# A change to a kernel

A Trainium2 kernel in raw Bass. Each change is traced through the code before it is run; then its result is given, and at the end why.

## The inputs

From the reference program:

~~~python
D_MODEL = 1024
BATCH = 1
SEQ = 512
DEPTH = 1
DEC_BATCH = 8
DEC_SEQ = 1
PAST_LEN = 4096
PAGE_SIZE = 128
N_META = 16
D_MIX = 2 * D_MODEL
SSD_WIDTH = D_MODEL // 1
SSD_HEAD_DIM = 64
SSD_HEADS = SSD_WIDTH // SSD_HEAD_DIM
SSD_GROUPS = 2
SSD_HPG = SSD_HEADS // SSD_GROUPS
SSD_STATE = 128
SSD_CONV = 4
SSD_CHUNK = 128
SSD_CONV_DIM = SSD_WIDTH + 2 * SSD_GROUPS * SSD_STATE
S5_WIDTH = D_MIX - SSD_WIDTH
S5_GROUP_CH = 16
S5_GROUPS = S5_WIDTH // S5_GROUP_CH
S5_STATE = 64
IN_COLS = SSD_WIDTH + SSD_CONV_DIM + SSD_HEADS + S5_WIDTH
MOE_GROUPS = 4
MOE_EPG = 8
MOE_EXPERTS = MOE_GROUPS * MOE_EPG
MOE_TOP_K = 2
MOE_D_FF = 512
EPS = 1e-6
kernel_name = 'hymba_ssd_s5_hiermoe_step'
~~~

The reference program's inputs, by name, type and shape:

~~~text
x_prompt: float32 [1, 512, 1024]
x_sample: float32 [8, 1, 1024]
state_ssd_conv: float32 [1, 8, 3, 1536]
state_ssd_ssm: float32 [1, 8, 16, 64, 128]
state_s5_re: float32 [1, 8, 64, 64]
state_s5_im: float32 [1, 8, 64, 64]
meta_tokens: float32 [16, 1024]
norm_mix: float32 [1, 1024]
w_in: float32 [1, 1024, 3600]
conv_w: float32 [1, 4, 1536]
conv_b: float32 [1, 1536]
dt_bias: float32 [1, 16]
a_log: float32 [1, 16]
d_ssd: float32 [1, 16]
ssd_norm: float32 [1, 1024]
s5_a_re: float32 [1, 64, 64]
s5_a_im: float32 [1, 64, 64]
s5_log_dt: float32 [1, 64]
s5_b_re: float32 [1, 64, 64, 16]
s5_b_im: float32 [1, 64, 64, 16]
s5_c_re: float32 [1, 64, 16, 64]
s5_c_im: float32 [1, 64, 16, 64]
s5_d: float32 [1, 64, 16]
w_glu: float32 [1, 1024, 1024]
b_glu: float32 [1, 1024]
s5_norm: float32 [1, 1024]
w_out: float32 [1, 2048, 1024]
norm_ffn: float32 [1, 1024]
router_coarse_w: float32 [1, 1024, 4]
router_coarse_b: float32 [1, 4]
router_fine_w: float32 [1, 4, 1024, 8]
router_fine_b: float32 [1, 4, 8]
w_gate: float32 [1, 32, 1024, 512]
w_up: float32 [1, 32, 1024, 512]
w_down: float32 [1, 32, 512, 1024]
norm_final: float32 [1024]
~~~

## The kernel

This version passes the check below. Parts that the changes do not touch are left out, as marked.

~~~python
from contextlib import ExitStack
import numpy as np
import concourse.bass as bass
from concourse import mybir
F32 = mybir.dt.float32
F32R = mybir.dt.float32r
BF16 = mybir.dt.bfloat16
I32 = mybir.dt.int32
ACT = mybir.ActivationFunctionType
ALU = mybir.AluOpType
AX = mybir.AxisListType
P = 128
D = 1024
KD = D // P
SEQ = 512
META = 16
NP_ = META + SEQ
NS = 8
N = NP_ + NS
SPLIT = 264
HALVES = ((0, SPLIT), (SPLIT, N))
TT = [(i * P, min(P, N - i * P)) for i in range(5)]
NT = N - META
HALF = NT // 2
HALVES_T = ((META, META + HALF), (META + HALF, N))
TR = [(i * P, min(P, NT - i * P)) for i in range(5)]
REST = TR[4][1]
CH = [(i * P, min(P, NP_ - i * P)) for i in range(5)]
EPS = 1e-6
HEADS, HD, NSTATE, CONV = 16, 64, 128, 4
XBC = 12
G5, C5, S5 = 64, 16, 64
J = 8
NC5 = NP_ // J
COL_S0 = NC5 + 1
COL_S7 = COL_S0 + NS
UC = COL_S7 + NS
WIN = 96
YC = COL_S7
E, EPG, EG, FF = 32, 8, 4, 512
T = 64
MAXT = E + (2 * NT) // (T + 1)
IDXC = 56
TURN = 19
RING = 2
LAST = (4, 0, 1, 2, 3)
WBUF = 3
BCW = 516
E_LOOP = E // WBUF
PF_GMIX, PF_CW, PF_CB, PF_D, PF_GSSD, PF_GS5, PF_BGLU, PF_ALOG, PF_N = 0, 8, 56, 68, 76, 84, 92, 100, 108
C_ID, C_TRI, C_SGN, C_M0, C_M1, C_VAL, C_TOK, C_IO, C_N = 0, 128, 256, 257, 258, 259, 264, 269, 333
MAGIC = 12582912.0
ABSENT = 4096.0
TWO_PI_HI, TWO_PI_MID = 6.28125, 0.0019340515136718750
TWO_PI_LO = 2 * np.pi - TWO_PI_HI - TWO_PI_MID
PI_F = 3.1415925
def build(nc, a):
    ctx = ExitStack()
    with ctx:
        def sb(name, shape, dt=F32):
            return ctx.enter_context(nc.sbuf_tensor("sb_" + name, shape, dt))
        def sem(name):
            return ctx.enter_context(nc.semaphore(name))
        def scratch(name, shape, dt=F32):
            return nc.dram_tensor(name, shape, dt, kind="Internal").ap()
        u_scr = scratch("u_scr", [D, N])
        y_scr = scratch("y_scr", [D, N])
        bc_scr = scratch("bc_scr", [NS, BCW])
        x_scr = scratch("x_scr", [NT, D])
        sum_scr = scratch("sum_scr", [NT, D])
        arena_at = -(-nc.sbuf_base // 32) * 32
        arena = sb("arena", [P, 47408])
        def rounded(name, off, *shape):
            return nc.alloc_sbuf_tensor_at("sb_" + name, [P, *shape], F32R, offset=arena_at + 4 * off)
        def part(off, *shape, p=(0, P)):
            n = int(np.prod(shape))
            v = arena[p[0]:p[1], off:off + n]
            if len(shape) == 1:
                return v
            names = "abcd"[:len(shape)]
            return v.rearrange(f"p ({' '.join(names)}) -> p {' '.join(names)}",
                               **{k: s for k, s in zip(names, shape)})
# ... lines 83 to 90 left out
        U = part(14944, 5328)
# ... lines 92 to 96 left out
        VT = [part(o, 32, J, C5) for o in (29488, 34352)]
# ... lines 98 to 107 left out
        def tv(i):
            return part(tmp + G5 * i, G5)
# ... lines 110 to 123 left out
        h0b = [part((30832 if i < 4 else 16176) + 1024 * i, 8, NSTATE) for i in range(NS)]
        smv = part(25392, 8, NSTATE)
        bcf = part(26416, NS * BCW)
        bcw = [part(26416 + BCW * i, BCW) for i in range(NS)]
        bcb = [part(26416 + BCW * i, 4, NSTATE) for i in range(NS)]
        yraw = part(14944, 8, N)
        yg = part(0, KD, N)
        sig = part(30832, KD, N)
        sq4, sqsum = part(8208, 4, NT), [part(44016 + NT * i, NT) for i in range(2)]
        root_b = [sqsum[0], part(9806, NT)]
        wo = [part(14944 + 1024 * i, KD, P) for i in range(3)]
        wo_lo, y_hi, y_lo = (
            [rounded(f"{name}{i}", off, KD, w) for i, off in enumerate(offs)] for name, w, offs in (
                ("wo_lo", P, (14944, 15968, 16992)),
                ("y_hi", N, (35632, 22448)), ("y_lo", N, (10656, 30832))))
        W_off = [35120, 22640, 10352]
        Wg = [part(o, KD, FF) for o in W_off]
        Wu = [part(o + 4096, KD, FF) for o in W_off]
        Wd = [part(o + 8192, 4, D) for o in W_off]
        Wd_to = [part(o + 8192, 2, 2 * D) for o in W_off]
        Wg_first = part(4096, KD, FF)
        xg = [part(1024 * i, D, p=(0, T)) for i in range(RING)]
        xst = part(8384, D, p=(0, T))
        xt = part(9408, KD, T)
        ht = part(9920, 2, P)
        Lt = part(9806, NT, p=(0, 36))
        first = xst
        root_of = part(10176, IDXC, p=(0, T))
        g8 = part(10344, KD)
        rt = [8192]
        def small(*shape):
            rt[0] += int(np.prod(shape))
            return part(rt[0] - int(np.prod(shape)), *shape)
        wr, gf, brow, iom = small(KD, 36), small(KD), small(36), small(E)
        lgt, rexp, pen = small(5, 36), small(5, EG), small(5, EG)
        O12, t64, masked = small(5, 2, E), small(5, 2, E), small(5, E)
        rank, hit = masked, t64.rearrange("p i k e -> p (i k e)")[:, 0:5 * E].rearrange("p (i e) -> p i e", e=E)
        cnt_e, incl = small(E), small(E + 1)
        oh0 = t64.rearrange("p i k e -> p i (k e)")
        slf, stf, below, around = small(5, 2), small(5, 2), small(5, 2), small(5, 2)
        Ob = small(5 * E // 2).bitcast(BF16).rearrange("p (i e) -> p i e", e=E)
        rm, m1, m2, r5, rdif, valt = (small(5) for _ in range(6))
        assert rt[0] <= 9806
        G = [part(10352 + 2048 * i, 2, D) for i in range(5)]
        gfin = part(20592, D)
        cst = sb("cst", [P, C_N])
        pf = sb("pf", [P, PF_N])
        ones = sb("ones", [P, P])
        kxf_at = -(-nc.sbuf_base // 32) * 32
        kxf = sb("kxf", [P, 2048 + 1024])
        hi_at = [rounded("wo_hi0", 18016, KD, P),
                 nc.alloc_sbuf_tensor_at("sb_wo_hi1", [P, KD, P], F32R, offset=kxf_at),
                 rounded("wo_hi2", 45088, KD, P)]
        hi_of = [o % 3 if o < 9 else (o + 1) % 2 for o in range(16)]
        wo_hi = [hi_at[i] for i in hi_of]
        Kx = kxf[:, 0:2048].rearrange("p (a j c) -> p a j c", a=16, j=J)
        dt_raw = kxf[0:HEADS, 2048:2048 + N]
        dK = sb("dK", [P, 16])
        Hs = kxf[:, 0:D].rearrange("p (h d) -> p h d", d=HD)
        x1 = [part(1024 * i, D) for i in range(4)] + [kxf[:, 0:D]]
        x1T = [part(19040 + NT * d, NT) for d in range(6)] + [kxf[:, D + NT * u:D + NT * u + NT] for u in range(2)]
        sqx = kxf[:, D + 2 * NT:D + 3 * NT]
        iomv = kxf[:, 2 * D + 608:2 * D + 608 + 5 * E].rearrange("p (i e) -> p i e", e=E)
        oh_row = kxf[:, D:D + 10 * T].rearrange("p (a t) -> p a t", t=T)
        oh_tile, oh_tok = (kxf[:, D + 10 * T + 10 * IDXC * i:D + 10 * T + 10 * IDXC * (i + 1)].rearrange(
            "p (a t) -> p a t", t=IDXC) for i in range(2))
        yo = [kxf[0:T, D + 1024 * u:D + 1024 * u + 1024] for u in range(2)]
        s5b = sb("s5b", [P, 14 * G5])
        Aj = s5b[:, 0:4 * G5].rearrange("p (o a g) -> p o a g", o=2, a=2)
        sst = s5b[:, 4 * G5:12 * G5].rearrange("p (b g) -> p b g", b=NS)
        rec = s5b[:, 12 * G5:14 * G5].rearrange("p (a g) -> p a g", a=2)
        sqx_sum = s5b[:, 0:NT]
        oh_root = s5b[:, 0:10 * IDXC].rearrange("p (a t) -> p a t", t=IDXC)
        sg, hh = (sst.rearrange("p b g -> p (b g)")[:, 256 * i:256 * i + 256] for i in range(2))
        ncp = sb("ncp", [P, XBC, CONV - 1])
# ... lines 199 to 209 left out
        ssum = sb("ssum", [P, 5])
        tok_of = sb("tok_of", [T, IDXC], I32)
        gate_of = sb("gate_of", [P, IDXC])
        idc = [sb(f"idc{i}", [T, 1], I32)[:] for i in range(RING)]
        rwc = [sb(f"rwc{i}", [T, 1], I32)[:] for i in range(2)]
        cum = sb("cum", [1, E + 1], I32)
        gate = sb("gate", [P, 2, 5])
        onb = sb("onb", [P, 2, P], BF16)
        ps = ctx.enter_context(nc.psum_tensor("ps", [P, 8, 512], F32))
        ident = cst[:, C_ID:C_ID + P]
        tri = cst[:, C_TRI:C_TRI + P]
        def bc(ap, axis, n):
            v = ap.unsqueeze(axis)
            return v.broadcast_to([*v.shape[:axis], n, *v.shape[axis + 1:]])
        ld_x = [sem(f"ld_x{i}") for i in range(2)]
        ld_const, ld_s5, ld_stk, ld_misc = sem("ld_const"), sem("ld_s5"), sem("ld_stk"), sem("ld_misc")
# ... lines 226 to 263 left out
        moe_ld, xs_sq, xs_st, xroot_done, x1t_mm, x1t_ev, lg_mm, sq_free = (
            sem(x) for x in ("moe_ld", "xs_sq", "xs_st", "xroot_done", "x1t_mm",
                             "x1t_ev", "lg_mm", "sq_free"))
# ... lines 267 to 272 left out
        idc_done, staged, xtr, xev, gmm, umm, silu, hr, htr, hev, dmm, yev = (sem(x) for x in (
            "idc_done", "staged", "xtr", "xev", "gmm", "umm", "silu", "hr", "htr", "hev", "dmm", "yev"))
        rwc_done, yst, yo_free = sem("rwc_done"), sem("yst"), sem("yo_free")
        sum_st = sem("sum_st")
# ... lines 277 to 281 left out
        def conv_tile(i):
            return 8 + i if i < 4 else i - 4
        def conv_dst(i):
            return xcB[:, i, :] if i < 4 else xcX[:, i - 4, :]
        NW = 36
        def wide_bank(w):
            return 0 if 20 <= w < 27 else 2 * (w % 2)
        def tile_bound(eng, i, least):
            return eng.value_load(cum[0:1, i], min_val=least, max_val=MAXT)
        block = ctx.enter_context(nc.Block())
        @block.sync
        def _(sp):
# ... lines 294 to 309 left out
            def ring_load(w):
                sp.wait_ge(wide_done, w - 2)
                src = a["wi"][w] if w < 28 else a["wglu"][w - 28]
                sp.dma_start(ring[w % 3], src.rearrange("p (k n) -> p k n", k=KD)).then_inc(ring_full[w % 3], 16)
# ... lines 314 to 318 left out
            def u_loads(half):
                for s in range(2):
                    sp.wait_ge(u_st[s], 32 * (half + 1))
                gs = slice(32 * half, 32 * half + 32)
                for j in range(J):
                    sp.dma_start(Ug[16 * j:16 * j + 16, gs, 0:NC5], usrc5[j][:, gs]).then_inc(u_ld[half], 16)
                sp.dma_start(Ug[0:16, gs, COL_S0:COL_S0 + NS], us5[:, gs]).then_inc(u_ld[half], 16)
                sp.dma_start(Ug[16 * (J - 1):16 * J, gs, COL_S7:COL_S7 + NS], us5[:, gs]).then_inc(u_ld[half], 16)
# ... lines 327 to 335 left out
            def toeplitz(r):
                for j in range(J):
                    sp.dma_start(Tm[16 * j:16 * j + 16, r::4, j:J, :],
                                 Kx[32 * r:32 * r + 16, :, 0:J - j, :]).then_inc(t_ld, 16)
# ... lines 340 to 356 left out
            def y_store(half):
                sp.wait_ge(y5_ev, 8 * half + 8)
                gs = slice(32 * half, 32 * half + 32)
                for j in range(J):
                    sp.dma_start(ydst[j][:, gs], Ug[16 * j:16 * j + 16, gs, 0:NC5]).then_inc(y5_st[half], 16)
                sp.dma_start(ysdst[:, gs], Ug[0:16, gs, COL_S0:COL_S0 + NS]).then_inc(y5_st[half], 16)
            def y_load(half):
                sp.dma_start(yraw[:, 4 * half:4 * half + 4],
                             y_scr.rearrange("(k p) n -> p k n", p=P)[:, 4 * half:4 * half + 4]).then_inc(yraw_ld[half], 16)
# ... lines 366 to 377 left out
            def wo_load(o):
                sp.dma_start(wo[o % 3], wsrc[:, 8 * (o // 8):8 * (o // 8) + 8,
                                             P * (o % 8):P * (o % 8) + P]).then_inc(wo_ld[o % 3], 16)
# ... lines 381 to 389 left out
            xsrc = a["xT"].rearrange("p (k n) -> p k n", k=KD)
            sp.dma_start(part(19040, 6, NT), xsrc[:, 0:6, META:N]).then_inc(x1_ld, 16)
            sp.dma_start(kxf[:, D:D + 2 * NT].rearrange("p (k n) -> p k n", k=2), xsrc[:, 6:8, META:N]).then_inc(x1_ld, 16)
            sp.wait_ge(hn_done, NS)
            sp.dma_start(Wu[1], usrc[1]).then_inc(wu_ld[1], 16)
            def next_wo(o):
                sp.wait_ge(o_mm, o - 2)
                wo_load(o)
# ... lines 398 to 402 left out
            sp.wait_ge(sqt_done, 2)
            sp.dma_start(gf, a["gffn"].rearrange("(k p) -> p k", p=P), allow_slow_non_contiguous=True).then_inc(moe_ld, 16)
            sp.dma_start(g8, a["gffn"].rearrange("(p k) -> p k", k=KD)).then_inc(moe_ld, 16)
            sp.dma_start(wr, a["wr"].rearrange("p (k n) -> p k n", k=KD)).then_inc(moe_ld, 16)
            sp.dma_start(brow, a["br"].rearrange("c o -> (c o)").partition_broadcast(P)).then_inc(moe_ld, 16)
            for o in range(7, 11):
                next_wo(o)
            sp.dma_start(Wu[0], usrc[0]).then_inc(wu_ld[0], 16)
            next_wo(11)
            next_wo(12)
            sp.dma_start(Wg[0], gsrc[1]).then_inc(wg_ld[0], 16)
            next_wo(13)
            next_wo(14)
            sp.dma_start(Wd_to[0], dsrc[0]).then_inc(wd_ld[0], 16)
            next_wo(15)
            sp.dma_start(Wg[2], gsrc[3]).then_inc(wg_ld[2], 16)
            sp.wait_ge(o_mm, 16)
            sp.dma_start(Wd_to[1], dsrc[1]).then_inc(wd_ld[1], 16)
            sp.dma_start(Wg[1], gsrc[2]).then_inc(wg_ld[1], 16)
            sp.dma_start(Wu[2], usrc[2]).then_inc(wu_ld[2], 16)
            sp.wait_ge(x1t_mm, 9)
            sp.dma_start(Wd_to[2], dsrc[2]).then_inc(wd_ld[2], 16)
            sp.wait_ge(slot_done, 1)
            def load_expert(s, up_src, down_src, before):
                done = tile_bound(sp, before, 1)
                sp.wait_ge(umm, done)
                sp.dma_start(Wu[s], up_src).then_inc(wu_ld[s], 16)
                sp.wait_ge(dmm, done + 1)
                sp.dma_start(Wd_to[s], down_src).then_inc(wd_ld[s], 16)
            def load_gate(s, gate_src, before):
                sp.wait_ge(gmm, tile_bound(sp, before, 1))
                sp.dma_start(Wg[s], gate_src).then_inc(wg_ld[s], 16)
            def of(w, e):
                return w[bass.ds(e, 1)].rearrange("a p k n -> (a p) k n")
            with sp.Fori(1, E_LOOP) as ep:
                for s in range(WBUF):
                    e = ep * WBUF + s
                    load_expert(s, of(usrc, e), of(dsrc, e), bass.ds(e - (WBUF - 1), 1))
                    load_gate(s, of(gsrc, e + 1), bass.ds(e - (WBUF - 2), 1))
            load_expert(0, usrc[30], dsrc[30], slice(28, 29))
            load_gate(0, gsrc[31], slice(29, 30))
            load_expert(1, usrc[31], dsrc[31], slice(29, 30))
            done = tile_bound(sp, slice(E_LOOP * WBUF, E_LOOP * WBUF + 1), 1)
            sp.wait_ge(dmm, done + 1)
            sp.dma_start(gfin, a["gfin"].partition_broadcast(P)).then_inc(moe_ld, 16)
            rows_done = tile_bound(sp, slice(E, E + 1), E)
            sp.wait_ge(yst, rows_done * 16)
            for i in LAST:
                t0, n = TR[i]
                sp.dma_start(G[i][0:n, 0], sum_scr[t0:t0 + n, :]).then_inc(gy[i], 16)
            for j, i in enumerate(LAST):
                t0, n = TR[i]
                sp.wait_ge(fo_done, j + 1)
                sp.dma_start(a["o_y"][META + t0:META + t0 + n, :], G[i][0:n, 0]).then_inc(outs, 16)
            sp.wait_ge(s5_out, 32)
            sp.wait_ge(ssm_out, 16)
            sp.wait_ge(outs, 16 * 8)
        @block.gpsimd
        def _(pl):
            cnt = [0]
            def link(ins):
                cnt[0] += 1
                ins.then_inc(pool, 1)
                pl.wait_ge(pool, cnt[0])
            nc.gpsimd.memset(U, 0.0).then_inc(u_zero, 1)
            pl.wait_ge(vt_mm, 8)
            HA = part(HA_off, 76, G5)
            nc.gpsimd.memset(HA[:, 75], 0.0)
            link(nc.gpsimd.memset(HA[:, 0], 0.0))
            pl.dma_start(HA[:, COL_S0:COL_S0 + NS].rearrange("p b g -> p (b g)"),
                         a["h0s5"].rearrange("r s b -> (r s) b")).then_inc(h0_ld, 16)
# ... lines 474 to 476 left out
            for c in range(NC5):
                here, nxt = HA[:, c], HA[:, c + 1]
                link(nc.gpsimd.tensor_tensor(rec[:, 0], Aj[:, 0, 0], here, ALU.mult))
                link(nc.gpsimd.tensor_tensor(rec[lo, 1], Aj[hi, 0, 1], here[hi], ALU.mult))
                link(nc.gpsimd.tensor_tensor(rec[hi, 1], Aj[lo, 0, 1], here[lo], ALU.mult))
                link(nc.gpsimd.tensor_tensor(nxt, nxt, rec[:, 0], ALU.add))
                link(nc.gpsimd.tensor_tensor(nxt, nxt, rec[:, 1], ALU.add))
            h0v = HA[:, COL_S0:COL_S0 + NS]
            link(nc.gpsimd.tensor_tensor(smp, bc(Aj[:, 1, 0], 1, NS), h0v, ALU.mult))
            link(nc.gpsimd.tensor_tensor(sst[:], sst[:], smp, ALU.add))
            link(nc.gpsimd.tensor_tensor(smp[lo], bc(Aj[hi, 1, 1], 1, NS), h0v[hi], ALU.mult))
            link(nc.gpsimd.tensor_tensor(smp[hi], bc(Aj[lo, 1, 1], 1, NS), h0v[lo], ALU.mult))
            nc.gpsimd.tensor_tensor(sst[:], sst[:], smp, ALU.add).then_inc(h_done, 1)
            pl.wait_ge(h_done, 1)
            pl.dma_start(a["o_s5p"].rearrange("r s g -> (r s) g"), HA[:, NC5]).then_inc(s5_out, 16)
# ... lines 492 to 496 left out
                pl.dma_start(h0b[b], hin[b]).then_inc(h0s_ld[1], 16)
            pl.wait_ge(ea_out, 1)
            pl.wait_ge(y5_mm, 16)
            pl.wait_ge(bc_st, 16)
            pl.wait_ge(s5_out, 32)
            pl.dma_start(bcf, bc_scr.rearrange("b c -> (b c)").partition_broadcast(P)).then_inc(bc_ld, 16)
            for b in range(2):
                pl.dma_start(h0b[b], hin[b]).then_inc(h0s_ld[0], 16)
            pl.wait_ge(bc_ld, 16)
            pl.wait_ge(h0s_ld[0], 32)
            pl.wait_ge(y5_st[1], 16 * 9)
            for b in range(2, 4):
                pl.dma_start(h0b[b], hin[b]).then_inc(h0s_ld[0], 16)
            for b in range(NS):
                pl.wait_ge(hn_done, b + 1)
                if b >= 2:
                    pl.wait_ge(h0s_st[b % 2], 16 * (b // 2))
                pl.dma_start(hout[b], h0b[b]).then_inc(h0s_st[b % 2], 16)
            pl.wait_ge(x1t_ev, 10)
            for i, (t0, n) in enumerate(TR):
                pl.dma_start(sum_scr[t0:t0 + n, :], x1[i][0:n]).then_inc(sum_st, 16)
            pl.wait_ge(tab_ev, 1)
            pl.wait_ge(xs_st, 80)
            pl.wait_ge(sum_st, 80)
            for u in (1, 0):
                nc.gpsimd.indirect_dma_start(xg[u], None, x_scr, bass.IndirectOffsetOnAxis(ap=tok_of[:, u:u + 1], axis=0),
                                             bounds_check=NT - 1, oob_is_err=False).then_inc(gath[u], 16)
            pl.wait_ge(gath[0], 16)
            nt = tile_bound(pl, slice(E, E + 1), E)
            with pl.Fori(0, (nt + RING - 1) // RING) as it:
                for u in range(RING):
                    pl.wait_ge(staged, it * RING + u + 1)
                    pl.nop(nofuse=True)
                    nc.gpsimd.tensor_copy(idc[u], tok_of[:, bass.ds(it * RING + u + RING, 1)]).then_inc(idc_done, 1)
                    pl.wait_ge(idc_done, it * RING + u + 1)
                    pl.nop(nofuse=True)
                    nc.gpsimd.indirect_dma_start(xg[u], None, x_scr, bass.IndirectOffsetOnAxis(ap=idc[u], axis=0),
                                                 bounds_check=NT - 1, oob_is_err=False).then_inc(gath[u], 16)
                    pl.wait_ge(yev, it * RING + u + 2)
                    pl.nop(nofuse=True)
                    nc.gpsimd.tensor_copy(rwc[u % 2], tok_of[:, bass.ds(it * RING + u, 1)]).then_inc(rwc_done, 1)
                    pl.wait_ge(rwc_done, it * RING + u + 1)
                    pl.nop(nofuse=True)
                    nc.gpsimd.indirect_dma_start(sum_scr, bass.IndirectOffsetOnAxis(ap=rwc[u % 2], axis=0), yo[u % 2], None,
                                                 bounds_check=NT - 1, oob_is_err=False, compute_op=ALU.add).then_inc(yst, 16)
                    pl.wait_ge(yst, (it * RING + u) * 16 + 16)
                    pl.nop(nofuse=True)
                    pl.sem_inc(yo_free, 1)
            for u in range(RING):
                pl.wait_ge(gath[u], ((nt + RING - 1) // RING) * 16 + 16)
            pl.nop(nofuse=True)
        @block.tensor
        def _(pe):
            mm = nc.tensor.matmul
            def wide(w):
                src = xgm if w < 2 else xn if w < 28 else yg
                pe.wait_ge(ring_full[w % 3], 16 * (w // 3 + 1))
                b0 = wide_bank(w)
                if 21 <= w <= 26:
                    pe.wait_ge(wide_free[(w - 1) % 2], (w - 1) // 2 + 1)
                elif w >= 2:
                    pe.wait_ge(wide_free[w % 2], w // 2)
                for k in range(KD):
                    if w == 0:
                        pe.wait_ge(xn_done, k + 1)
                    if w == 2:
                        pe.wait_ge(xn_done, KD + k + 1)
                    if w == 28:
                        pe.wait_ge(gelu_done, k + 1)
                    for h, (t0, t1) in enumerate(HALVES if w < 20 else HALVES_T):
                        last = mm(ps[:, b0 + h, 0:t1 - t0], ring[w % 3][:, k, :], src[:, k, t0:t1],
                                  start=k == 0, stop=k == KD - 1)
                last.then_inc(wide_done, 1)
            def mean_square(src, done, each, tiles=KD):
                for k in range(tiles):
                    if each is not None:
                        pe.wait_ge(each, k + 1)
                    for h, (t0, t1) in enumerate(HALVES):
                        last = mm(ps[:, 4 + h, 0:t1 - t0], ones[:], src[:, k, t0:t1], start=k == 0, stop=k == tiles - 1)
                last.then_inc(done, 1)
            def v_transposes(half):
                pe.wait_ge(vt_done, half + 1)
                for rd in range(8 * half, 8 * half + 8):
                    if rd >= 4:
                        pe.wait_ge(vt_ev, rd - 3)
                    for q in range(4):
                        last = nc.tensor.transpose(ps[:, 4 + rd % 4, q * P:(q + 1) * P],
                                                   VT[half][:, (4 * rd + q) % 32].rearrange("p j c -> p (j c)"), ident)
                    last.then_inc(vt_mm, 1)
            def state_inputs(rd):
                if rd % 8 == 0:
                    pe.wait_ge(u_ld[rd // 8], 160)
                if rd >= 2:
                    pe.wait_ge(v_ev, rd - 1)
                for q in range(4):
                    g = 4 * rd + q
                    last = mm(ps[:, 4 + rd % 2, q * WIN:q * WIN + UC], Vm[g // 32][:, g % 32], U[:, g * UC:g * UC + UC],
                              start=True, stop=True)
                last.then_inc(v_mm, 1)
            wide(0)
# ... lines 597 to 609 left out
            for gq in range(16):
                for r in range(4):
                    g = 4 * gq + r
                    last = mm(ps[32 * r:32 * r + 32, 4 + gq // 4, (gq % 4) * P:(gq % 4) * P + P],
                              Bb[:, g * C5:(g + 2) * C5], Wp[:, g, 0:J, :], start=True, stop=True)
            last.then_inc(k_mm, 1)
            for w in (10, 11):
                wide(w)
            pe.wait_ge(ld_misc, 96)
            pe.wait_ge(k_ev, 1)
            for h, (t0, t1) in enumerate(HALVES):
                for k in range(KD):
                    last = mm(ps[0:HEADS, 6 + h, 0:t1 - t0], wdt[:, k, :], xn[:, k, t0:t1],
# ... lines 623 to 663 left out
            def state_outputs(first, n):
                pe.wait_ge(h_done, 1)
                for rd in range(first, first + n):
                    if rd >= 2:
                        pe.wait_ge(y5_ev, rd - 1)
                    for q in range(4):
                        g = 4 * rd + q
                        last = mm(ps[:, 2 + rd % 2, q * WIN:q * WIN + YC], Wp[:, g, 1:J + 1, :], HAv[:, g, 0:YC],
                                  start=True, stop=True)
                    last.then_inc(y5_mm, 1)
# ... lines 674 to 686 left out
            def ssd_b(c):
                n = CH[c][1]
                pe.wait_ge(d_done, c + 1)
                for i in range(4):
                    if i >= 2:
                        pe.wait_ge(l_exp, 4 * c + i - 1)
                    mm(ps[0:n, 2 + i % 2, 0:4 * n], strict[0:n, 0:n], Dm[0:n, 4 * i:4 * i + 4, 0:n],
                       start=True, stop=True).then_inc(cb_mm, 1)
            def ssd_y_off(c):
                t0, n = CH[c]
                for g in range(2):
                    pe.wait_ge(l_exp, 4 * c + 3 + g)
                    mm(ps[0:n, 2 + g, :], xcB[:, 2 + g, t0:t0 + n], Hs[:, 8 * g:8 * g + 8, :],
                       start=True, stop=True).then_inc(yo_mm, 1)
            def ssd_c(c):
                n = CH[c][1]
# ... lines 703 to 762 left out
            def root_sums(i):
                pe.wait_ge(sqt_done, i + 1)
                for h in range(2):
                    last = mm(ps[:, 4 + h, 0:HALF], ones[:], sqsum[i][:, HALF * h:HALF * h + HALF], start=True, stop=True)
                last.then_inc(ms_done, 1)
            def x1_turn(d):
                pe.wait_ge(o_ev, 9 + d)
                if d >= 2:
                    pe.wait_ge(x1t_ev, d - 1)
                for i in range(4):
                    last = nc.tensor.transpose(ps[:, 4 + d % 2, i * P:(i + 1) * P], x1T[d][:, i * P:(i + 1) * P], ident)
                last.then_inc(x1t_mm, 1)
            def logits(d):
                if d == 0:
                    pe.wait_ge(wr_done, 1)
                for h in range(2):
                    last = mm(ps[0:36, 6 + h, 0:HALF], wr[:, d, :], x1T[d][:, HALF * h:HALF * h + HALF],
                              start=d == 0, stop=d == KD - 1)
                if d == KD - 1:
                    last.then_inc(lg_mm, 1)
# ... lines 783 to 829 left out
            last.then_inc(ms_done, 1)
            pe.wait_ge(x1t_ev, 8)
            for i, (t0, n) in enumerate(TR):
                last = nc.tensor.transpose(ps[0:n, 4, 36 * i:36 * i + 36], Lt[:, t0:t0 + n], cst[0:36, C_ID:C_ID + 36])
# ... lines 834 to 836 left out
            for d in range(KD):
                last = nc.tensor.transpose(ps[0:REST, d // 4, (d % 4) * P:(d % 4 + 1) * P], x1T[d][:, 4 * P:NT], ident)
            last.then_inc(x1t_mm, 1)
            def keep_busy(n):
                for _ in range(n):
                    mm(ps[:, 6, 0:256], ones[:], cst[:, 0:256], start=True, stop=True)
# ... lines 843 to 853 left out
            first_bound = tile_bound(pe, slice(1, 2), 1)
            pe.wait_ge(x1t_ev, 10)
            for i, (t0, n) in enumerate(TR):
                for r in range(2):
                    last = mm(ps[64 * r:64 * r + 64, 4, :], oh0[0:n, i, :], x1[i][0:n, 512 * r:512 * r + 512],
                              start=i == 0, stop=i == 4)
            last.then_inc(x1t_mm, 1)
            pe.wait_ge(oh_done, 1)
            for j in range(10):
                last = mm(ps[0:T, 6, 256:256 + IDXC], oh_row[:, j, :], oh_tok[:, j, :], start=j == 0, stop=j == 9)
            last.then_inc(tab_mm, 1)
            def x_turn(rows_):
                for k in range(KD):
                    last = nc.tensor.transpose(ps[:, 2, k * T:(k + 1) * T], rows_[:, k::KD], cst[0:T, C_ID:C_ID + T])
                last.then_inc(xtr, 1)
            pe.wait_ge(x1t_ev, 12)
            x_turn(first)
            pe.wait_ge(oh_done, 2)
# ... lines 872 to 877 left out
            def x_transposes(q):
                pe.wait_ge(staged, q + 1)
                pe.nop(nofuse=True)
                x_turn(xst)
            def expert(gate_w, gate_ld, gate_turn, s, turn, q0, q1):
                with pe.Fori(q0, q1) as q:
                    pe.wait_ge(xev, q + 1)
                    pe.wait_ge(gate_ld, gate_turn * 16 + 16)
                    pe.wait_ge(silu, q + 1)
                    for k in range(KD):
                        for r in range(2):
# ... lines 889 to 905 left out
                    pe.wait_ge(wd_ld[s], turn * 16 + 16)
                    pe.wait_ge(yev, q + 1)
                    for k in range(4):
                        for r in range(2):
# ... lines 910 to 919 left out
            pe.sem_inc(xtr, RING - 1)
            pe.wait_ge(yev, tile_bound(pe, slice(E, E + 1), E) + 1)
            pe.sem_inc(gmm, RING - 1)
            pe.sem_inc(dmm, RING - 1)
        @block.scalar
        def _(ac):
            act_ = nc.scalar.activation
            cnt = [0]
            def link(ins):
                cnt[0] += 1
                ins.then_inc(act, 1)
                ac.wait_ge(act, cnt[0])
# ... lines 932 to 944 left out
            def send_u(w):
                ac.wait_ge(wide_free[w % 2], w // 2 + 1)
                ac.dma_start(u_scr[w * P:(w + 1) * P, :], uD[w % 2]).then_inc(u_st[w % 2], 16)
            def evac_u(w):
                ac.wait_ge(wide_done, w + 1)
                if w >= 2:
                    ac.wait_ge(u_st[w % 2], 16 * (w // 2))
                b0 = 2 * (w % 2)
                dst = uD[w % 2]
                dj = dst[:, 0:NP_].rearrange("p (j m) -> p j m", j=J)
                act_(dj[:, :, 0:33], ps[:, b0, 0:SPLIT].rearrange("p (m j) -> p j m", j=J), ACT.Copy)
                act_(dj[:, :, 33:66], ps[:, b0 + 1, 0:SPLIT].rearrange("p (m j) -> p j m", j=J), ACT.Copy)
                act_(dst[:, NP_:N], ps[:, b0 + 1, SPLIT:N - SPLIT], ACT.Copy).then_inc(wide_free[w % 2], 1)
                send_u(w)
# ... lines 959 to 971 left out
            def conv_silu(i):
                ac.wait_ge(conv_done, i + 1)
                dst = conv_dst(i)
                act_(dst, dst, ACT.Silu).then_inc(silu_done, 1)
            def v_evac(rd):
                ac.wait_ge(vt_mm, rd + 1)
                act_(Vm[rd // 8][:, 4 * (rd % 8):4 * (rd % 8) + 4],
                     ps[:, 4 + rd % 4, :].rearrange("p (q x) -> p q x", q=4), ACT.Copy).then_inc(vt_ev, 1)
            def states_evac(rd):
                ac.wait_ge(v_mm, rd + 1)
                src = ps[:, 4 + rd % 2, 0:4 * WIN].rearrange("p (q c) -> p q c", q=4)
                act_(part(HA_off, 76, G5)[:, 1:67, 4 * rd:4 * rd + 4].rearrange("p c g -> p g c"), src[:, :, 0:NC5], ACT.Copy)
                act_(sst[:, :, 4 * rd:4 * rd + 4].rearrange("p c g -> p g c"), src[:, :, COL_S7:COL_S7 + NS],
                     ACT.Copy).then_inc(v_ev, 1)
# ... lines 986 to 1029 left out
            def decays(c):
                n = CH[c][1]
                for h in range(HEADS):
                    last = act_(Dm[0:n, h, 0:n], tri[0:n, 0:n], ACT.Copy, scale=dav[0:n, c, h:h + 1])
                last.then_inc(d_done, 1)
# ... lines 1035 to 1043 left out
            def segment_exp(c):
                n = CH[c][1]
                for i in range(4):
                    ac.wait_ge(cb_mm, 4 * c + i + 1)
                    act_(Lm[0:n, 4 * i:4 * i + 4, 0:n], ps[0:n, 2 + i % 2, 0:4 * n].rearrange("p (h l) -> p h l", h=4),
                         ACT.Exp).then_inc(l_exp, 1)
# ... lines 1050 to 1054 left out
            def z_evac(w):
                ac.wait_ge(wide_done, w + 1)
                b0 = wide_bank(w)
                for h, (t0, t1) in enumerate(HALVES_T):
                    last = act_(zT[:, w - 20, t0:t1], ps[:, b0 + h, 0:HALF], ACT.Copy)
                last.then_inc(wide_free[w % 2], 1)
            def b_tokens(c):
                n = CH[c][1]
                ac.wait_ge(sa_mm, c + 1)
                act_(btok[0:n], ps[0:n, 6, 0:2 * P].rearrange("p (a q) -> p a q", a=2), ACT.Copy).then_inc(sa_eva, 1)
            def sample_decay(b):
                ac.wait_ge(smv_done, b + 1)
                for i in range(8):
                    last = act_(h0b[b][:, i], h0b[b][:, i], ACT.Copy, scale=eA[:, i, b:b + 1])
                last.then_inc(hdec_done, 1)
# ... lines 1070 to 1088 left out
            def high_part(i, src, gcol, k):
                act_(y_hi[i][:, k, META:], src[:, k, META:], ACT.Copy, scale=pf[:, gcol + k:gcol + k + 1]).then_inc(yh_done, 1)
            def square(i, src, k):
                if k == 0 and i:
                    ac.wait_ge(sqt_done, i)
                if k == 4:
                    ac.wait_ge(sq_free, i + 1)
                act_(sq4[:, k % 4, :], src[:, k, META:], ACT.Square).then_inc(sq_done, 1)
            def root_wide(i):
                ac.wait_ge(root_in, i + 2)
                act_(root_b[i], root_b[i], ACT.Sqrt).then_inc(root_out, 1)
            def wo_high(o):
                ac.wait_ge(wo_ld[o % 3], 16 * (o // 3 + 1))
                if hi_of[o] in hi_of[:o]:
                    ac.wait_ge(o_mm, max(b for b in range(o) if hi_of[b] == hi_of[o]) + 1)
                act_(wo_hi[o][:], wo[o % 3], ACT.Copy).then_inc(wo_hid, 1)
# ... lines 1105 to 1160 left out
            def x1_square(d):
                ac.wait_ge(o_ev, 9 + d)
                if 2 <= d < 7:
                    ac.wait_ge(sq_free, 1 + d)
                if d == 7:
                    ac.wait_ge(sqt_done, 3)
                act_(sqx if d else sqx_sum, x1T[d], ACT.Square).then_inc(sq_done, 1)
            def x1_rows(d):
                ac.wait_ge(x1t_mm, d + 1)
                for i in range(4):
                    last = act_(x1[i][:, d * P:(d + 1) * P], ps[:, 4 + d % 2, i * P:(i + 1) * P], ACT.Copy)
                last.then_inc(x1t_ev, 1)
            ac.wait_ge(s5_out, 32)
            for d in range(4):
# ... lines 1175 to 1188 left out
            x1_square(7)
            ac.wait_ge(lg_mm, 1)
            act_(Lt.rearrange("p (h n) -> p h n", h=2), ps[0:36, 6:8, 0:HALF], ACT.Copy).then_inc(x1t_ev, 1)
            ac.wait_ge(root_in, 4)
            act_(ssum[:], ssum[:], ACT.Sqrt).then_inc(root_out, 1)
            x1_rows(7)
            ac.wait_ge(ssm_out, 16)
            ac.wait_ge(x1t_mm, 9)
            for h in range(2):
                last = act_(x1[4][0:REST, 512 * h:512 * h + 512], ps[0:REST, h, :], ACT.Copy)
            last.then_inc(x1t_ev, 1)
            ac.wait_ge(x1t_ev, 10)
            for i, (t0, n) in enumerate(TR):
                ac.dma_start(x_scr[t0:t0 + n, :], x1[i][0:n, :]).then_inc(xs_st, 16)
            ac.wait_ge(r_in, 1)
            act_(rexp, rexp, ACT.Exp).then_inc(r_out, 1)
            ac.wait_ge(r_in, 2)
            act_(rdif, rdif, ACT.Exp).then_inc(r_out, 1)
            ac.wait_ge(x1t_mm, 10)
            ac.wait_ge(oh_done, 2)
            act_(first[:, 0:512], ps[0:64, 4, :], ACT.Copy).then_inc(x1t_ev, 1)
            ac.wait_ge(slot_done, 1)
            nt = tile_bound(ac, slice(E, E + 1), E)
            for s_, v_ in ((silu, 1), (yev, 1), (yo_free, 2)):
                ac.sem_inc(s_, v_)
            ac.wait_ge(tab_mm, 3)
            act_(root_of, ps[0:T, 5, T:T + IDXC], ACT.Copy)
            act_(gate_of[0:64], ps[0:T, 5, 0:IDXC], ACT.Copy)
            link(act_(gate_of[64:128], ps[0:T, 5, 0:IDXC], ACT.Copy))
            ac.wait_ge(xtr, 2)
            ac.sem_inc(staged, 1)
            with ac.Fori(0, (nt + RING - 1) // RING) as it:
                for u in range(RING):
                    q = it * RING + u
                    ac.wait_ge(silu, q + 1)
                    ac.wait_ge(gmm, q + 1)
                    ac.wait_ge(hr, q + 1)
                    act_(sg, ps[:, 0, 0:256], ACT.Silu).then_inc(silu, 1)
                    ac.wait_ge(staged, q + 1)
                    ac.wait_ge(xtr, q + 2)
                    ac.wait_ge(gath[(u + 1) % RING], it * 16 + 16 + 16 * ((u + 1) // RING))
                    act_(xst, xg[(u + 1) % RING], ACT.Copy, scale=root_of[:, bass.ds(q + 1, 1)]).then_inc(staged, 1)
                    ac.wait_ge(dmm, q + 2)
                    ac.wait_ge(yo_free, q + 1)
                    act_(yo[u % 2][:, 0:512], ps[0:64, 4, :], ACT.Copy, scale=gate_of[0:64, bass.ds(q, 1)])
                    act_(yo[u % 2][:, 512:1024], ps[64:128, 4, :], ACT.Copy,
                         scale=gate_of[64:128, bass.ds(q, 1)]).then_inc(yev, 1)
                ac.nop(nofuse=True)
            ac.nop(nofuse=True)
            act_(sqx_sum[:, 0:1], ones[:, 0:1], ACT.Sqrt)
            for j in range(6):
                if j < 5:
                    i = LAST[j]
                    n = TR[i][1]
                    ac.wait_ge(gy[i], 16)
                    act_(G[i][0:n, 1], G[i][0:n, 0], ACT.Square, accum_out=ssum[0:n, i:i + 1]).then_inc(xs_sq, 1)
# ... lines 1245 to 1249 left out
        def _(dv):
            V = nc.vector
            cnt = [0]
            def link(ins):
                cnt[0] += 1
                ins.then_inc(dve, 1)
                dv.wait_ge(dve, cnt[0])
            def tt(o, x, y, op):
                link(V.tensor_tensor(o, x, y, op))
            def ts(o, x, s1, s2, op0, op1=None):
                if op1 is None:
                    link(V.tensor_scalar(o, x, s1, None, op0))
                else:
                    link(V.tensor_scalar(o, x, s1, s2, op0, op1))
            def stt(o, x, s, y, op0, op1):
                link(V.scalar_tensor_tensor(o, x, s, y, op0, op1))
# ... lines 1266 to 1283 left out
            def root(rms, want):
                for h, (t0, t1) in enumerate(HALVES):
                    last = V.tensor_scalar(rms[:, t0:t1], ps[:, 4 + h, 0:t1 - t0], 1.0 / D, EPS, ALU.mult, ALU.add)
                last.then_inc(root_in, 1)
                dv.wait_ge(root_out, want)
                link(V.reciprocal(rms, rms))
# ... lines 1290 to 1302 left out
            def scaled_u(w):
                dv.wait_ge(wide_done, w + 1)
                b0 = 2 * w
                dj = uD[w][:, 0:NP_].rearrange("p (j m) -> p j m", j=J)
                rj = rms0[:, 0:NP_].rearrange("p (m j) -> p j m", j=J)
                for h in range(2):
                    V.tensor_tensor(dj[:, :, 33 * h:33 * h + 33], ps[:, b0 + h, 0:SPLIT].rearrange("p (m j) -> p j m", j=J),
                                    rj[:, :, 33 * h:33 * h + 33], ALU.mult)
                V.tensor_tensor(uD[w][:, NP_:N], ps[:, b0 + 1, SPLIT:N - SPLIT], rms0[:, NP_:N],
                                ALU.mult).then_inc(wide_free[w], 1)
# ... lines 1313 to 1394 left out
            for s_ in range(2):
                dv.wait_ge(u_st[s_], 64)
            conv(0)
            conv(1)
# ... lines 1399 to 1459 left out
            def sample_c(b):
                dv.wait_ge(bc_ld, 16)
                dv.wait_ge(h0s_ld[b // 4], 32 if b < 2 else 64)
                tt(smv.rearrange("p (g i) n -> p g i n", g=2), bc(bcb[b][:, 2:4], 2, 4),
                   h0b[b].rearrange("p (g i) n -> p g i n", g=2), ALU.mult)
                V.tensor_reduce(ysm[:, b, :], smv, AX.X, ALU.add).then_inc(smv_done, 1)
                dv.wait_ge(smv_done, b + 1)
            def sample_update(b):
                dv.wait_ge(hdec_done, b + 1)
                for i in range(8):
                    last = V.scalar_tensor_tensor(h0b[b][:, i], bcb[b][:, i // 4], xds[:, i, b:b + 1], h0b[b][:, i],
                                                  ALU.mult, ALU.add)
                last.then_inc(hn_done, 1)
            Ug = U[:, 0:G5 * UC].rearrange("p (g c) -> p g c", g=G5)
            def s5_add(first):
                for rd in range(first, first + 8):
                    dv.wait_ge(y5_mm, rd + 1)
                    o = Ug[:, 4 * rd:4 * rd + 4, 0:YC]
                    V.tensor_tensor(o, o, ps[:, 2 + rd % 2, 0:4 * WIN].rearrange("p (q c) -> p q c", q=4)[:, :, 0:YC],
                                    ALU.add).then_inc(y5_ev, 1)
            def off_diagonal(c, n):
                for g in range(2):
                    dv.wait_ge(yo_mm, 2 * c - 1 + g)
                    V.tensor_tensor(Yo[0:n, 8 * g:8 * g + 8, :],
                                    ps[0:n, 2 + g, :].rearrange("p (h d) -> p h d", d=HD),
                                    bc(dE[0:n, c, 0, 8 * g:8 * g + 8], 2, HD), ALU.mult).then_inc(yo_ev, 1)
                for g in range(2):
                    hs = Hs[:, 8 * g:8 * g + 8, :]
                    tt(hs, hs, bc(dE[:, c, 1, 8 * g:8 * g + 8], 2, HD), ALU.mult)
# ... lines 1489 to 1545 left out
            def root_square(i):
                dv.wait_ge(ms_done, i + 2)
                for h in range(2):
                    last = V.tensor_scalar(root_b[i][:, HALF * h:HALF * h + HALF], ps[:, 4 + h, 0:HALF], 1.0 / D, EPS,
                                           ALU.mult, ALU.add)
                last.then_inc(root_in, 1)
            def root_inverse(i):
                dv.wait_ge(root_out, i + 2)
                link(V.reciprocal(root_b[i], root_b[i]))
            def low_parts(i, src, gcol, ks):
                dv.wait_ge(sq_done, KD * (i + 1) + ks[-1] + 1)
                for k in ks:
                    dv.wait_ge(yh_done, 8 * i + k + 1)
                    V.scalar_tensor_tensor(y_lo[i][:, k, META:], src[:, k, META:], pf[:, gcol + k:gcol + k + 1],
                                           y_hi[i][:, k, META:].bitcast(F32), ALU.mult, ALU.subtract).then_inc(ys_done, 1)
            def sum_first(i):
                dv.wait_ge(sq_done, KD * (i + 1) + 4)
                tt(sq4[:, 0:2], sq4[:, 0:2], sq4[:, 2:4], ALU.add)
                V.tensor_tensor(sqsum[i], sq4[:, 0], sq4[:, 1], ALU.add).then_inc(sq_free, 1)
            def sum_second(i):
                dv.wait_ge(sq_done, KD * (i + 2))
                tt(sq4[:, 0:2], sq4[:, 0:2], sq4[:, 2:4], ALU.add)
                tt(sqsum[i], sqsum[i], sq4[:, 0], ALU.add)
                V.tensor_tensor(sqsum[i], sqsum[i], sq4[:, 1], ALU.add).then_inc(sqt_done, 1)
            def gate_product(k):
                dv.wait_ge(wide_free[k % 2], (28 + k) // 2 + 1)
                V.tensor_tensor(sig[:, k, META:], sig[:, k, META:], yg[:, k, META:], ALU.mult).then_inc(y2_done, 1)
            def wo_low(o):
                dv.wait_ge(wo_hid, o + 1)
                V.tensor_tensor(wo_lo[o % 3][:], wo[o % 3], wo_hi[o][:].bitcast(F32), ALU.subtract).then_inc(wo_lod, 1)
# ... lines 1576 to 1594 left out
            def pair(v):
                return v.rearrange("p (h n) -> p h n", h=2)
            def project_out(o):
                d = o % 8
                dv.wait_ge(o_mm, o + 1)
                src = ps[:, 2 * (o % 2):2 * (o % 2) + 2, 0:HALF]
                tt(src, src, pair(root_b[o // 8]), ALU.mult)
                V.tensor_tensor(pair(x1T[d]), pair(x1T[d]), src, ALU.add).then_inc(o_ev, 1)
            def x1_sum(d):
                dv.wait_ge(sq_done, 3 * KD + d + 1)
                V.tensor_tensor(sqx_sum, sqx_sum, sqx, ALU.add).then_inc(sqt_done if d == 6 else sq_free, 1)
# ... lines 1606 to 1670 left out
            def best(m, hot):
                link(V.tensor_reduce(m, masked, AX.X, ALU.max))
                tt(hit, masked, bc(m, 2, E), ALU.is_equal)
                tt(hit, hit, iomv, ALU.mult)
                link(V.tensor_reduce(r5, hit, AX.X, ALU.min))
                tt(hot, io32, bc(r5, 2, E), ALU.is_equal)
# ... lines 1677 to 1708 left out
            tt(oh_tile, bc(flat(stf), 2, IDXC), bc(io64[:, 0:IDXC], 1, 10), ALU.is_equal)
            V.tensor_tensor(oh_tok, oh_tile, bc(flat(below), 2, IDXC), ALU.mult).then_inc(oh_done, 1)
            by_pair = oh_tile.rearrange("p (i k) t -> p i k t", k=2)
            tt(oh_root.rearrange("p (i k) t -> p i (k t)", k=2), oh_tile.rearrange("p (i k) t -> p i (k t)", k=2),
# ... lines 1713 to 1719 left out
            tt(gate[:, 1, :], gate[:, 0, :], rdif, ALU.mult)
            V.tensor_tensor(by_pair, by_pair, bc(gate[:].rearrange("p k i -> p i k"), 3, IDXC), ALU.mult).then_inc(oh_done, 1)
            dv.wait_ge(x1t_mm, 10)
            V.tensor_copy(first[:, 512:1024], ps[64:128, 4, :]).then_inc(x1t_ev, 1)
            dv.wait_ge(tab_mm, 1)
            V.tensor_scalar(tok_of[:], ps[0:T, 6, 256:256 + IDXC], -1.0, ABSENT, ALU.mult, ALU.add).then_inc(tab_ev, 1)
            dv.wait_ge(oh_done, 2)
            dv.wait_ge(xtr, 2)
# ... lines 1728 to 1731 left out
            with dv.Fori(0, nt) as q:
                dv.wait_ge(silu, q + 2)
                dv.wait_ge(umm, q + 1)
                dv.wait_ge(htr, q + 1)
# ... lines 1736 to 1743 left out
            def mean_square(j):
                s_ = ssum[:, LAST[j]:LAST[j] + 1]
                dv.wait_ge(xs_sq, j + 1)
                V.tensor_scalar(s_, s_, 1.0 / D, EPS, ALU.mult, ALU.add).then_inc(root_in, 1)
            dv.wait_ge(moe_ld, 80)
            mean_square(0)
# ... lines 1750 to 1758 left out
def kernel(**inputs):
# ... lines 1760 to 1764 left out
    def feat(v):
        v = v.reshape(v.shape[0] // P, P, -1)
        return np.ascontiguousarray(v.transpose(1, 0, 2)).reshape(P, -1)
    def tiles(w):
        w = w.reshape(KD, P, w.shape[1] // P, P)
        return np.ascontiguousarray(w.transpose(2, 1, 0, 3)).reshape(w.shape[2], P, KD * P)
# ... lines 1771 to 1813 left out
    a = {k: nc.dram_tensor(k, v.shape, mybir.dt.from_np(v.dtype), kind="ExternalInput").ap() for k, v in ins.items()}
    a |= {k: nc.dram_tensor(k, s, F32, kind="ExternalOutput").ap() for k, s in outs.items()}
# ... lines 1816 to 1831 left out
~~~

## The check

Each version is built for the chip and then run in the instruction-level simulator with its race detector on. The run must end, and the outputs must be finite and agree with the reference within bounds. A version can fail by a data race, a semaphore race, a deadlock, NaN or inf, wrong values, a read of memory that it has not written, or a refusal by the build. The simulator fills memory that was never written with NaN and refuses most reads of bytes that still belong to an earlier tile.

## Change 1, to the kernel above

~~~diff
--- before.py
+++ after.py
@@ -42,7 +42,7 @@
 MAXT = E + (2 * NT) // (T + 1)
 IDXC = 56
 TURN = 19
-RING = 2
+RING = 4
 LAST = (4, 0, 1, 2, 3)
 WBUF = 3
 BCW = 516
@@ -139,10 +139,11 @@
         W_off = [35120, 22640, 10352]
         Wg = [part(o, KD, FF) for o in W_off]
         Wu = [part(o + 4096, KD, FF) for o in W_off]
-        Wd = [part(o + 8192, 4, D) for o in W_off]
-        Wd_to = [part(o + 8192, 2, 2 * D) for o in W_off]
+        D_off = [43312, 30832, 0]
+        Wd = [part(o, 4, D) for o in D_off]
+        Wd_to = [part(o, 2, 2 * D) for o in D_off]
         Wg_first = part(4096, KD, FF)
-        xg = [part(1024 * i, D, p=(0, T)) for i in range(RING)]
+        xg = [part(18544 + 1024 * i, D, p=(0, T)) for i in range(RING)]
         xst = part(8384, D, p=(0, T))
         xt = part(9408, KD, T)
         ht = part(9920, 2, P)
@@ -164,8 +165,8 @@
         Ob = small(5 * E // 2).bitcast(BF16).rearrange("p (i e) -> p i e", e=E)
         rm, m1, m2, r5, rdif, valt = (small(5) for _ in range(6))
         assert rt[0] <= 9806
-        G = [part(10352 + 2048 * i, 2, D) for i in range(5)]
-        gfin = part(20592, D)
+        G = [part(o, 2, D) for o in (1024, 3072, 5120, 10352, 12400)]
+        gfin = part(0, D)
         cst = sb("cst", [P, C_N])
         pf = sb("pf", [P, PF_N])
         ones = sb("ones", [P, P])
@@ -420,7 +421,8 @@
             sp.dma_start(Wd_to[1], dsrc[1]).then_inc(wd_ld[1], 16)
             sp.dma_start(Wg[1], gsrc[2]).then_inc(wg_ld[1], 16)
             sp.dma_start(Wu[2], usrc[2]).then_inc(wu_ld[2], 16)
-            sp.wait_ge(x1t_mm, 9)
+            sp.wait_ge(sum_st, 80)
+            sp.wait_ge(x1t_mm, 10)
             sp.dma_start(Wd_to[2], dsrc[2]).then_inc(wd_ld[2], 16)
             sp.wait_ge(slot_done, 1)
             def load_expert(s, up_src, down_src, before):
@@ -446,7 +448,7 @@
             sp.wait_ge(dmm, done + 1)
             sp.dma_start(gfin, a["gfin"].partition_broadcast(P)).then_inc(moe_ld, 16)
             rows_done = tile_bound(sp, slice(E, E + 1), E)
-            sp.wait_ge(yst, rows_done * 16)
+            sp.wait_ge(yst, rows_done * 16 + 16)
             for i in LAST:
                 t0, n = TR[i]
                 sp.dma_start(G[i][0:n, 0], sum_scr[t0:t0 + n, :]).then_inc(gy[i], 16)
@@ -512,16 +514,15 @@
                 if b >= 2:
                     pl.wait_ge(h0s_st[b % 2], 16 * (b // 2))
                 pl.dma_start(hout[b], h0b[b]).then_inc(h0s_st[b % 2], 16)
-            pl.wait_ge(x1t_ev, 10)
-            for i, (t0, n) in enumerate(TR):
-                pl.dma_start(sum_scr[t0:t0 + n, :], x1[i][0:n]).then_inc(sum_st, 16)
             pl.wait_ge(tab_ev, 1)
             pl.wait_ge(xs_st, 80)
-            pl.wait_ge(sum_st, 80)
-            for u in (1, 0):
+            for u in (1, 2, 3, 0):
                 nc.gpsimd.indirect_dma_start(xg[u], None, x_scr, bass.IndirectOffsetOnAxis(ap=tok_of[:, u:u + 1], axis=0),
                                              bounds_check=NT - 1, oob_is_err=False).then_inc(gath[u], 16)
+            pl.wait_ge(sum_st, 80)
             pl.wait_ge(gath[0], 16)
+            nc.gpsimd.indirect_dma_start(sum_scr, bass.IndirectOffsetOnAxis(ap=tok_of[:, IDXC - 1:IDXC], axis=0), xg[0], None,
+                                         bounds_check=NT - 1, oob_is_err=False, compute_op=ALU.add).then_inc(yst, 16)
             nt = tile_bound(pl, slice(E, E + 1), E)
             with pl.Fori(0, (nt + RING - 1) // RING) as it:
                 for u in range(RING):
@@ -536,14 +537,14 @@
                     pl.nop(nofuse=True)
                     nc.gpsimd.tensor_copy(rwc[u % 2], tok_of[:, bass.ds(it * RING + u, 1)]).then_inc(rwc_done, 1)
                     pl.wait_ge(rwc_done, it * RING + u + 1)
-                    pl.nop(nofuse=True)
-                    nc.gpsimd.indirect_dma_start(sum_scr, bass.IndirectOffsetOnAxis(ap=rwc[u % 2], axis=0), yo[u % 2], None,
-                                                 bounds_check=NT - 1, oob_is_err=False, compute_op=ALU.add).then_inc(yst, 16)
                     pl.wait_ge(yst, (it * RING + u) * 16 + 16)
                     pl.nop(nofuse=True)
                     pl.sem_inc(yo_free, 1)
+                    nc.gpsimd.indirect_dma_start(sum_scr, bass.IndirectOffsetOnAxis(ap=rwc[u % 2], axis=0), yo[u % 2], None,
+                                                 bounds_check=NT - 1, oob_is_err=False, compute_op=ALU.add).then_inc(yst, 16)
             for u in range(RING):
                 pl.wait_ge(gath[u], ((nt + RING - 1) // RING) * 16 + 16)
+            pl.wait_ge(yst, ((nt + RING - 1) // RING) * RING * 16 + 16)
             pl.nop(nofuse=True)
         @block.tensor
         def _(pe):
@@ -1204,12 +1205,14 @@
             act_(rexp, rexp, ACT.Exp).then_inc(r_out, 1)
             ac.wait_ge(r_in, 2)
             act_(rdif, rdif, ACT.Exp).then_inc(r_out, 1)
+            for i, (t0, n) in enumerate(TR):
+                ac.dma_start(sum_scr[t0:t0 + n, :], x1[i][0:n]).then_inc(sum_st, 16)
             ac.wait_ge(x1t_mm, 10)
             ac.wait_ge(oh_done, 2)
             act_(first[:, 0:512], ps[0:64, 4, :], ACT.Copy).then_inc(x1t_ev, 1)
             ac.wait_ge(slot_done, 1)
             nt = tile_bound(ac, slice(E, E + 1), E)
-            for s_, v_ in ((silu, 1), (yev, 1), (yo_free, 2)):
+            for s_, v_ in ((silu, 1), (yev, 1), (yo_free, 1)):
                 ac.sem_inc(s_, v_)
             ac.wait_ge(tab_mm, 3)
             act_(root_of, ps[0:T, 5, T:T + IDXC], ACT.Copy)
~~~

### Trace

1. The hunks in the diff's order:
   - `RING` 2 to 4: sizes `xg`, `idc`, the Pool and ACT loops, and the `RING - 1` increments.
   - `D_off = [43312, 30832, 0]`: `Wd[2]`/`Wd_to[2]` move from 18544 to 0. `xg` moves from 0 to 18544 and has four slots.
   - `G` moves to 1024, 3072, 5120, 10352, 12400, and `gfin` to 0.
   - SP: the `Wd_to[2]` load waits `sum_st` 80 and `x1t_mm` 10. The tail wait on `yst` grows by 16.
   - Pool: the `sum_scr` stores leave, the first gathers run over (1, 2, 3, 0), and a scatter with column 55 is added. The loop's scatter moves after the `yst` wait and `yo_free` increment, and a tail wait is added.
   - ACT: it issues the `sum_scr` stores after `r_out` 2, and `yo_free` starts at 1.

2. Layout in words. `Wd` slots are 4096 wide: 43312..47408, 30832..34928, 0..4096. The arena ends at 47408. `Wg[2]` is 10352..14448, `Wu[2]` 14448..18544, `Wg[1]` 22640 and up. `xg` is 18544..22640, which fits exactly. `Wg_first` is 4096..8192, so it touches neither `Wd[2]` nor the small tables at 8192. The live matrices are disjoint.

3. What did `xg` land on? Among others it covers the end of `wo_hi[0]` (18016..19040), `x1T[0..5]` (19040..22160) and the start of `y_hi[1]` (22448 and up). The gathers wait `tab_ev` 1, which follows `tab_mm` 1, which PE raises after `x1t_mm` 10 and so after the logits, the transposes and all output matmuls. ACT's squares precede its `x_scr` stores, and Pool waits `xs_st` 80. The old readers are finished.

4. Could absent rows leave unwritten bytes in `xg`? `h0b[4..7]` wrote 20272..24368 and `yraw`, `x1T` and `wo_hi` wrote the rest, all finite data. The ABSENT value 4096 exceeds `NT-1` = 519, so such rows keep stale finite data, and `root_of` scales them by zero. No NaN source appears.

5. `Wd_to[2]` overwrites `x1[0..3]`. The readers are the `sum_scr` stores (`sum_st` 80), the `oh0` matmul and the `x_scr` stores. The count of `x1t_mm` is eight turns, one REST group, then `oh0` as 10, so the matmul is covered. The `x_scr` stores raise `xs_st`, which SP does not await. Both store groups are issued from ACT, `x_scr` first, with the same `TR` shapes, hence the same split over engines. The Trainium skill on DMA says that when a later descriptor of one queue completes, the earlier one has finished reading, though not writing. Only the read of `x1` matters here, so `sum_st` 80 covers it in that sense. No semaphore states it directly, so a stricter detector is a residual risk.

6. Can the new waits block? ACT issues the sum stores after `r_in` 2, from DVE's routing work. PE reaches `x1t_mm` 10 before any expert loop. SP withholds `Wd_to[2]` and what follows it in its queue, and the earlier expert loads are already issued. No printed cycle is seen. `x1[4]` lies in `kxf[0:1024]`, while `yo` and the one-hot tables start at 1024, so the later read still finds its data.

7. Gathers by hand. ACT at q=0 reads `xg[1]` after `gath[1]` 16; at q=3 it reads `xg[0]` after `gath[0]` 32, the gather of column 4. Pool refills slot u at q after `staged` q+1: for q=1, ACT raised 2 after reading `xg[1]`. With `nt` at most `MAXT` = 48, the last q is 47 and the column 51, below 56; `root_of` reaches column 48. `idc[u]` is rewritten only after ACT has seen the earlier gather complete, since `staged` implies it.

8. The scatter chain. The added scatter brings `yst` to 16. At q=0 Pool waits 16, raises `yo_free` to 2 and issues scatter 0. At q=1 it waits 32, exactly all issued so far, then raises 3 and issues scatter 1. At q=7 it waits 128, the added one plus 0..6. Two scatters are never in flight together, so no partial counts can mix and the accumulates into `sum_scr` stay apart. That satisfies the accumulate warning.

9. Buffers of the chain. ACT at q=1 needs `yo_free` 2 and writes unused `yo[1]`. At q=2 it needs 3, raised after scatter 0 finished reading `yo[0]`. `rwc[0]` is rewritten at q=2 after q=1's wait for 32, so scatter 0 is done with it. The start value 1 fits.

10. The added scatter reads `xg[0]`, and the loop's first refill of `xg[0]` waits for `staged` 1 and `idc_done` 1, not for `yst`. Is that a write over a live read? The scatter follows `gath[0]` 16 and its column 55 lies beyond 48+3 tiles, so every row holds 4096 and is dropped by `bounds_check`: nothing reaches `sum_scr` and no row needs moving. The initial contents of `xg[0]` are never consumed, because tile 0 comes through `first`. At value level it is harmless. As a pair of access patterns it is ordered only by Pool's queue, which the skill does not call a completion order. This remains an open risk.

11. Padding tiles. With nt=41, Pool and ACT run 44. PE raises `xtr`, `gmm` and `dmm` by `RING - 1` = 3, enough for q=41..43. `silu`, `yev` and `staged` are raised by ACT itself. `hr` comes from DVE, whose closing lines are left out, so its extra increment cannot be checked. Gate columns there are zero and the scatter rows absent.

12. The end. SP waits `yst` at nt*16+16, and because scatters are serial this means the added one and all nt real ones. Padding scatters may still be issued beside the `G` loads, but their rows are out of bounds. `gfin` at 0..1024 and `G[0]` at 1024 follow `dmm` past expert 29, the last user of slot 2. `G[1]` lies partly on slot 2's `Wd[2]` and partly on `Wg_first`, and `G[2]` lies in `Wg_first`, used only by expert 0. `G[3]` and `G[4]` cover `Wg[2]`, last used by expert 30. All are finished by then. `G` and `xg` do not overlap, so trailing gathers do no harm. The declaration of `gath` is left out.

13. Weighing: counts, bounds and layout agree on every printed line. Ranked risks are a detector objecting to `xg[0]` in step 10, then to `x1` in step 5, then the unseen `hr` count. The riskiest new access is `Wd_to[2]` over `x1`, closed by `sp.wait_ge(sum_st, 80)` with the same-queue read order and by `sp.wait_ge(x1t_mm, 10)`. The forecast is a pass, with a data race as the main alternative.

Verdict before the run: it passes the check (chance of passing: 60 in 100).

### Result

The version passed the check. It also gave the right result on a Trainium2 chip.

## Why change 1 passed

A near version failed with a data race:

~~~text
RaceCondition: Single-core race (core 0)
WRITE(sb_arena) without proper synchronization with prior op READ(sb_arena) which is PE instruction #2073, but this WRITE is only synchronized with PE instructions through #2036. The current op is SDMA packets on HWDGE queue of SP (qSPDynamicHW) engines 0,1,2,3,4,5,6,7,8,9,10,11,12,13,14,15 (#155 on engine 0).
Prior Instruction I-3810 :  PE Matmult wait:S[x1t_ev]>=10 out=[dt.float32@ps_set+2048:[[4096, 64], [1, 512]]] in=[dt.float32@sb_arena_set:[[47408, 128], [1, 512]], dt.float32@sb_arena_set+9096:[[47408, 128], [1, 64]]] start_tensor_calc=True stop_tensor_calc=False tile_size=(128, 64) tile_position=(0, 0) 
[cut]
~~~

From that version to this one:

~~~diff
--- before.py
+++ after.py
@@ -423,4 +423,5 @@
             sp.dma_start(Wu[2], usrc[2]).then_inc(wu_ld[2], 16)
             sp.wait_ge(sum_st, 80)
+            sp.wait_ge(x1t_mm, 10)
             sp.dma_start(Wd_to[2], dsrc[2]).then_inc(wd_ld[2], 16)
             sp.wait_ge(slot_done, 1)
~~~

The change moves `Wd_to[2]` from 18544 to 0, 4096 wide, so its first load now lands on `x1[0]` to `x1[3]`. Three kinds of reader must be finished: the `x_scr` stores, the `sum_scr` stores, and the `oh0` matmuls on PE. The line `sp.wait_ge(sum_st, 80)` covers only the DMA side.

PE is covered by `sp.wait_ge(x1t_mm, 10)`. Eight turns and the REST group bring `x1t_mm` to 9, and the last `oh0` matmul raises it to 10.

The near version lacks exactly that line. Its message names PE Matmult I-3810 with `wait:S[x1t_ev]>=10`, output at `ps_set+2048` (bank 4) and moving input at arena offset 0, 512 wide: the first `oh0` matmul, reading `x1[0]`. The SP DMA was synchronized with PE only through #2036, and the read is #2073. The deciding rule comes from the message: a DMA write needs a wait that covers an earlier PE read of the same bytes.

In the kernel before the change the wait for 9 sufficed, because `Wd_to[2]` lay at 18544, over `x1T` and not over `x1`. The reordered scatter chain also holds: at each q Pool waits for `yst` at q*16+16, everything issued so far, before the next accumulate. The near version on a chip: not run.

The trace in hindsight. The forecast was right. Step 5 decided it: it listed the readers of `x1` and counted `x1t_mm` to 10 at the `oh0` matmul, the pair that the near version's message names. The pass shows that the checker accepts both doubts as written: in step 5 the `x_scr` reads, with SP awaiting only `sum_st`, and in step 10 the refill of `xg[0]` beside the added scatter's read. Whether queue order alone guarantees the latter on the chip is not shown by one right result. Step 11 rested on left-out lines for `hr`; the run ended, so that count sufficed for the tile count `nt` of that run, which is not printed.

To carry over. When a load's destination moves onto another buffer, list that buffer's readers on every engine and match each to a wait with its count. A wait on the DMA stores of the buffer does not cover a matmul that reads it, where the stores' issuer had not waited for that matmul before issuing them.
